# Moving the last background modulation half-sum from the first gated-conv product to the layer-norm stage, with its accumulators, tile order and waits

A Trainium2 kernel in raw Bass, reviewed for correctness before it was run.

## The reference

~~~python
import jax, jax.numpy as jnp
from jax import lax
import numpy as np
D_MODEL = 1024
BATCH = 1
SEQ = 128
DEPTH = 2
DEC_BATCH = 1
DEC_SEQ = 512
PAST_LEN = 128
GRID_W = 64
N_MIXERS = 2
N_MLA = (DEPTH + 1) // 2
N_CONV = DEPTH // 2
N_HEADS = 8
Q_LORA = 512
KV_LORA = 256
QK_NOPE = 128
QK_ROPE = 64
QK_DIM = QK_NOPE + QK_ROPE
V_DIM = 128
ROPE_THETA = 10000.0
CONV_WIDTH = 31
CONV_PAD = (CONV_WIDTH - 1) // 2
D_FF = ((8 * D_MODEL // 3 + 255) // 256) * 256
Q_BLOCK = 128
EPS = 1e-6
kernel_name = "hybrid_mla_conformer_diffusion_step"
def rms_norm(x, g):
    xf = x.astype(jnp.float32)
    y = xf * lax.rsqrt(jnp.mean(xf * xf, axis=-1, keepdims=True) + EPS)
    return (y * g.astype(jnp.float32)).astype(x.dtype)
def layer_norm(x, g, b):
    xf = x.astype(jnp.float32)
    mu = jnp.mean(xf, axis=-1, keepdims=True)
    var = jnp.mean(jnp.square(xf - mu), axis=-1, keepdims=True)
    y = (xf - mu) * lax.rsqrt(var + EPS)
    return (y * g.astype(jnp.float32) + b.astype(jnp.float32)).astype(x.dtype)
def modulation(cond, w_mod, b_mod):
    m = jax.nn.silu(cond) @ w_mod + b_mod
    return jnp.split(m[..., None, :], 6, axis=-1)
def axial_rope_tables(T):
    rows = T // GRID_W
    t = jnp.arange(T)
    row = jnp.repeat(jnp.arange(rows), GRID_W).astype(jnp.float32)
    col = (t % GRID_W).astype(jnp.float32)
    ax = QK_ROPE // 2
    inv = 1.0 / (ROPE_THETA ** (jnp.arange(0, ax, 2, dtype=jnp.float32) / ax))
    ar = row[:, None] * inv[None, :]
    ac = col[:, None] * inv[None, :]
    cos = jnp.concatenate([jnp.cos(ar), jnp.cos(ar), jnp.cos(ac), jnp.cos(ac)], axis=-1)
    sin = jnp.concatenate([jnp.sin(ar), jnp.sin(ar), jnp.sin(ac), jnp.sin(ac)], axis=-1)
    return cos, sin
def apply_rope(x, cos, sin):
    nope, pe = x[..., :QK_NOPE], x[..., QK_NOPE:].astype(jnp.float32)
    r1, r2, c1, c2 = jnp.split(pe, 4, axis=-1)
    rot = jnp.concatenate([-r2, r1, -c2, c1], axis=-1)
    pe = pe * cos[None, :, None, :] + rot * sin[None, :, None, :]
    return jnp.concatenate([nope, pe.astype(x.dtype)], axis=-1)
def mla_compress(h, w_dq, q_norm, w_uq, w_dkv, kv_norm, q_hn):
    B, T, _ = h.shape
    cq = rms_norm(h @ w_dq, q_norm)
    q = rms_norm((cq @ w_uq).reshape(B, T, N_HEADS, QK_DIM), q_hn)
    kv = h @ w_dkv
    ckv = rms_norm(kv[..., :KV_LORA], kv_norm)
    kpe = kv[..., KV_LORA:]
    return q, ckv, kpe
def mla_expand(ckv, kpe, w_ukv, k_hn):
    B, T, _ = ckv.shape
    kvu = (ckv @ w_ukv).reshape(B, T, N_HEADS, QK_NOPE + V_DIM)
    k_nope, v = kvu[..., :QK_NOPE], kvu[..., QK_NOPE:]
    k_pe = jnp.broadcast_to(kpe[:, :, None, :], (B, T, N_HEADS, QK_ROPE))
    k = rms_norm(jnp.concatenate([k_nope, k_pe], axis=-1), k_hn)
    return k, v
def block_attention(q, k, v):
    B, T, H, Dk = q.shape
    nb = T // Q_BLOCK
    qb = q.reshape(B, nb, Q_BLOCK, H, Dk).transpose(1, 0, 2, 3, 4)
    scale = Dk ** -0.5
    def one_block(qblk):
        s = jnp.einsum('bqhd,bkhd->bhqk', qblk, k).astype(jnp.float32) * scale
        p = jax.nn.softmax(s, axis=-1).astype(v.dtype)
        return jnp.einsum('bhqk,bkhd->bqhd', p, v)
    o = lax.map(one_block, qb)
    return o.transpose(1, 0, 2, 3, 4).reshape(B, T, H * V_DIM)
def conformer_conv(h, w_pw1, b_pw1, w_dw, b_dw, ln_g, ln_b, w_pw2, b_pw2):
    a = h @ w_pw1 + b_pw1
    g = a[..., :D_MODEL] * jax.nn.sigmoid(a[..., D_MODEL:])
    y = lax.conv_general_dilated(
        g, w_dw[:, None, :].astype(g.dtype), window_strides=(1,),
        padding=[(CONV_PAD, CONV_PAD)], dimension_numbers=('NWC', 'WIO', 'NWC'),
        feature_group_count=D_MODEL) + b_dw
    y = jax.nn.silu(layer_norm(y, ln_g, ln_b))
    return y @ w_pw2 + b_pw2
def swiglu(h, w_gate, w_up, w_down):
    return (jax.nn.silu(h @ w_gate) * (h @ w_up)) @ w_down
def setup_inputs(seed: int = 0) -> dict:
    key = jax.random.key(seed)
    ks = iter(jax.random.split(key, 64))
    f32 = jnp.float32
    def w(shape, fan_in, mult=1.0):
        return jax.random.normal(next(ks), shape, f32) * (mult * fan_in ** -0.5)
    def gain(shape):
        return 1.0 + 0.02 * jax.random.normal(next(ks), shape, f32)
    def bias(shape):
        return 0.01 * jax.random.normal(next(ks), shape, f32)
    D = D_MODEL
    return {
        "x_prompt": jax.random.normal(next(ks), (BATCH, SEQ, D), f32),
        "x_sample": jax.random.normal(next(ks), (DEC_BATCH, DEC_SEQ, D), f32),
        "cache_ckv": jax.random.normal(next(ks), (DEC_BATCH, N_MLA, PAST_LEN, KV_LORA), f32),
        "cache_kpe": jax.random.normal(next(ks), (DEC_BATCH, N_MLA, PAST_LEN, QK_ROPE), f32),
        "c": jax.random.normal(next(ks), (DEC_BATCH, D), f32),
        "c_ctx": jax.random.normal(next(ks), (D,), f32),
        "w_mod": w((DEPTH, D, 6 * D), D, 0.5),
        "b_mod": bias((DEPTH, 6 * D)),
        "norm_mix": gain((DEPTH, D)),
        "norm_ffn": gain((DEPTH, D)),
        "mla_w_dq": w((N_MLA, D, Q_LORA), D),
        "mla_q_norm": gain((N_MLA, Q_LORA)),
        "mla_w_uq": w((N_MLA, Q_LORA, N_HEADS * QK_DIM), Q_LORA),
        "mla_w_dkv": w((N_MLA, D, KV_LORA + QK_ROPE), D),
        "mla_kv_norm": gain((N_MLA, KV_LORA)),
        "mla_w_ukv": w((N_MLA, KV_LORA, N_HEADS * (QK_NOPE + V_DIM)), KV_LORA),
        "mla_q_hnorm": gain((N_MLA, QK_DIM)),
        "mla_k_hnorm": gain((N_MLA, QK_DIM)),
        "mla_w_o": w((N_MLA, N_HEADS * V_DIM, D), N_HEADS * V_DIM),
        "conv_w_pw1": w((N_CONV, D, 2 * D), D),
        "conv_b_pw1": bias((N_CONV, 2 * D)),
        "conv_w_dw": w((N_CONV, CONV_WIDTH, D), CONV_WIDTH),
        "conv_b_dw": bias((N_CONV, D)),
        "conv_ln_g": gain((N_CONV, D)),
        "conv_ln_b": bias((N_CONV, D)),
        "conv_w_pw2": w((N_CONV, D, D), D),
        "conv_b_pw2": bias((N_CONV, D)),
        "ffn_w_gate": w((DEPTH, D, D_FF), D),
        "ffn_w_up": w((DEPTH, D, D_FF), D),
        "ffn_w_down": w((DEPTH, D_FF, D), D_FF),
    }
def reference(x_prompt, x_sample, cache_ckv, cache_kpe, c, c_ctx,
              w_mod, b_mod, norm_mix, norm_ffn,
              mla_w_dq, mla_q_norm, mla_w_uq, mla_w_dkv, mla_kv_norm, mla_w_ukv,
              mla_q_hnorm, mla_k_hnorm, mla_w_o,
              conv_w_pw1, conv_b_pw1, conv_w_dw, conv_b_dw, conv_ln_g, conv_ln_b,
              conv_w_pw2, conv_b_pw2,
              ffn_w_gate, ffn_w_up, ffn_w_down):
    xp = x_prompt
    xs = x_sample
    cos, sin = axial_rope_tables(xs.shape[1])
    new_ckv, new_kpe = [], []
    for l in range(DEPTH):
        sh1_c, sc1_c, g1_c, sh2_c, sc2_c, g2_c = modulation(c_ctx, w_mod[l], b_mod[l])
        sh1_s, sc1_s, g1_s, sh2_s, sc2_s, g2_s = modulation(c, w_mod[l], b_mod[l])
        hp = rms_norm(xp, norm_mix[l]) * (1.0 + sc1_c) + sh1_c
        hs = rms_norm(xs, norm_mix[l]) * (1.0 + sc1_s) + sh1_s
        j = l // N_MIXERS
        if l % N_MIXERS == 0:
            args = (mla_w_dq[j], mla_q_norm[j], mla_w_uq[j], mla_w_dkv[j],
                    mla_kv_norm[j], mla_q_hnorm[j])
            qp, ckv_p, kpe_p = mla_compress(hp, *args)
            kp, vp = mla_expand(ckv_p, kpe_p, mla_w_ukv[j], mla_k_hnorm[j])
            op = block_attention(qp, kp, vp) @ mla_w_o[j]
            new_ckv.append(ckv_p)
            new_kpe.append(kpe_p)
            qs, ckv_s, kpe_s = mla_compress(hs, *args)
            qs = apply_rope(qs, cos, sin)
            ks_, vs_ = mla_expand(ckv_s, kpe_s, mla_w_ukv[j], mla_k_hnorm[j])
            ks_ = apply_rope(ks_, cos, sin)
            kc, vc = mla_expand(cache_ckv[:, j], cache_kpe[:, j], mla_w_ukv[j], mla_k_hnorm[j])
            os_ = block_attention(qs, jnp.concatenate([kc, ks_], axis=1),
                                  jnp.concatenate([vc, vs_], axis=1)) @ mla_w_o[j]
        else:
            cargs = (conv_w_pw1[j], conv_b_pw1[j], conv_w_dw[j], conv_b_dw[j],
                     conv_ln_g[j], conv_ln_b[j], conv_w_pw2[j], conv_b_pw2[j])
            op = conformer_conv(hp, *cargs)
            os_ = conformer_conv(hs, *cargs)
        xp = xp + g1_c * op
        xs = xs + g1_s * os_
        hp = rms_norm(xp, norm_ffn[l]) * (1.0 + sc2_c) + sh2_c
        hs = rms_norm(xs, norm_ffn[l]) * (1.0 + sc2_s) + sh2_s
        xp = xp + g2_c * swiglu(hp, ffn_w_gate[l], ffn_w_up[l], ffn_w_down[l])
        xs = xs + g2_s * swiglu(hs, ffn_w_gate[l], ffn_w_up[l], ffn_w_down[l])
    state_ckv = jnp.stack(new_ckv, axis=1)
    state_kpe = jnp.stack(new_kpe, axis=1)
    return (xp, xs, state_ckv, state_kpe)
_drawn_inputs = setup_inputs
def setup_inputs(seed=0):
    import zlib
    import numpy as np
    out = dict(_drawn_inputs(seed))
    spreads = {}
    factors = {'cache_ckv': 6.065,
     'cache_kpe': 8.0,
     'b_mod': 4.171,
     'norm_mix': 2.968,
     'norm_ffn': 6.611,
     'mla_q_norm': 8.0,
     'mla_kv_norm': 2.949,
     'mla_q_hnorm': 8.0,
     'mla_k_hnorm': 8.0,
     'conv_b_pw1': 64.0,
     'conv_b_dw': 52.423,
     'conv_ln_g': 64.0,
     'conv_ln_b': 64.0,
     'conv_b_pw2': 64.0}
    for name, (base, spread) in spreads.items():
        noise = np.random.default_rng([zlib.crc32(name.encode()), seed]).standard_normal(out[name].shape)
        drawn = base * np.exp(spread * noise) if base else spread * noise
        out[name] = __import__('jax').numpy.asarray(drawn.astype(out[name].dtype))
    for name, factor in factors.items():
        out[name] = (out[name] * factor).astype(out[name].dtype)
    return out
~~~

## The kernel before

This version passed the check below.

Parts that the change does not touch are left out, as marked.

~~~python
from contextlib import ExitStack
import numpy as np
import concourse.bass as bass
from concourse import mybir
P = 128
F32 = mybir.dt.float32
F32R = mybir.dt.float32r
I32 = mybir.dt.int32
ALU = mybir.AluOpType
ACT = mybir.ActivationFunctionType
CTX, LAT = 128, 512
TOK = CTX + LAT
PAST = 128
KEYS = CTX + PAST + LAT
D = 1024
KT = D // P
HALF = TOK // 2
HEADS, NOPE, ROPE, VD = 8, 128, 64, 128
QK = NOPE + ROPE
QL, KVL = 512, 256
QLT, KVT = QL // P, KVL // P
FF = 2816
FT = FF // P
TAPS, PAD = 31, 15
GRID_W = 64
THETA = 10000.0
EPS = 1e-6
RUN = CTX + PAD + LAT
GPW = RUN + 2 * PAD + 3
PE_TAPS = (11, 8, 7, 7, 7, 7, 10, 19)
ACT_TAPS = 3
TAPS_BEHIND = 12
TAP0 = tuple(sum(PE_TAPS[:i]) for i in range(KT))
CHALF = (RUN + 1) // 2
DIAG_SLOTS = 15
QT = TOK // P
NKT = KEYS // P
DOWN_K = (8, 8, 6)
HW = TOK + 4
SHIFTS = HALF + 2
FIRST_ACTS = (0, 3)
FIRST_SCALED = (0, 4)
HID_SLOTS = 10
UNIT = 2048
SEGS = ((0, CTX, 0), (CTX, TOK, 1))
PSEGS = ((0, 0, CTX, 0, 0), (0, CTX, HALF, CTX, 1), (1, 0, HALF, HALF, 1))
CSEGS = ((0, 0, CTX, 0), (0, CTX + PAD, CHALF, CTX), (1, 0, RUN - CHALF, CHALF - PAD))
# ... lines 48 to 68 left out
COLG = 32
GROUPS = P // COLG
N_ROWS = 6
ROW_SLOTS = 4
RB_STEP = 0
GLU_RB_STEP = KT - 1
EARLY_DIAGS = 8
FIRST_DIAGS = 6
SHIFT_DIAGS = 12
MIDWAY = 4
FIRST_BG = 5
LOW_BY_DMA = 2
SUM_BY_DMA = 6
SHIFT_TAP = 6
CENTRE_BY_DMA = 2
EARLY = 2
N_HALF = 2 * (12 - FIRST_BG)
BG_SLOTS = 6
BGW_ROUND = N_HALF * KT % BG_SLOTS
HOLD = 12
BG_CATCH_UP = 4
# ... lines 90 to 97 left out
LAST_DOWN = (1, len(DOWN_K) - 1)
N_VEC = 18
Y_GROUPS = ((0, 4), (4, 7), (7, 8))
def tile_order():
    o = [("x", t) for t in range(QT)] + ["vec"]
    o += [("stat", "mix0"), ("turn", "mix0"), ("rb", "mix0"), ("mrow", 0), ("mods", 0), ("mrow", 1), ("mods", 1)]
    o += [("dkv", 0), ("dkv", 1), "late", ("dkv", 2), ("stat", "ck"), ("dq", 0), ("rb", "ck"), "kpstat", ("dq", 1), "kprot"]
    o += [("dq", 2), "ctxout", ("dq", 3), ("kn", 0), ("stat", "cq"), ("pe", 0), ("vt", 0), ("rot", 0), ("qn", 0), ("v", 0)]
    even = lambda h, n: [(n, h)] if h % 2 == 0 else []
    o += [("hsum", 0), ("hst", 0), ("s", 0, 0), ("rk", 0), ("s", 0, 1)]
    for h in range(HEADS):
        more = h + 1 < HEADS
        rows = h < N_ROWS
        o += [("s", h, t) for t in range(0 if h else 2, 2)]
        if h and h - 1 < N_ROWS:
# ... lines 113 to 117 left out
        if more:
            o += [("hsum", h + 1), *even(h + 1, "rot")]
        o += [("pt", h, t) for t in range(3, QT)] + [("ma", h, 0)] * rows + [("o", h, 0)]
        if more:
            o += [("hst", h + 1)]
        o += [("o", h, 1), ("o", h, 2)]
        if more:
            o += [("v", h + 1), ("rk", h + 1)] + [("ma", h, 1)] * rows
    o += [("wo", m) for m in range(KT)]
    def ffn(l):
        r = [("stat", f"ffn{l}"), ("gate", l, 0), ("rb", f"ffn{l}"), ("gate", l, 1), ("up", l, 0), ("up", l, 1)]
        for step, (kind, a, _) in enumerate(ffn_steps()):
            mh, mh2 = [[("mh", j)] if j is not None else [] for j in bg_sums(l, step)]
            if kind == "pair":
                r += [("gate", l, a), ("gate", l, a + 1), *mh, ("up", l, a), *mh2, ("up", l, a + 1)] if a else []
            else:
                r += [("down", l, a, 0), *mh]
                for m in range(1, KT):
                    r += [("down", l, a, m)] + ([("y", m - 1)] if (l, a) == LAST_DOWN else [])
        return r
    o += ffn(0) + [("stat", "mix1"), ("a", 0), ("rb", "mix1"), ("mh", N_HALF - 1), ("b", 0)]
    for i in range(1, KT):
        o += [("a", i), ("b", i), ("cv", i - 1)]
    o += ["shift", ("cv", KT - 1)]
    o += [("srow", "ln"), ("stat", "ln"), ("turn", "ln"), "mu", ("rb", "ln")] + [("pw2", m) for m in range(KT)] + ffn(1)
    o += [("y", KT - 1)]
    return {n: i for i, n in enumerate(o)}
def ffn_steps():
    steps, f = [], 0
    for c, n in enumerate(DOWN_K):
        end = sum(DOWN_K[:c + 1])
# ... lines 149 to 153 left out
def program(nc, x_prompt, x_sample, cache_ckv, cache_kpe, c, c_ctx, w_mod, b_mod, norm_mix, norm_ffn,
            w_dq, q_norm, w_uq, w_dkv, kv_norm, w_ukv, q_hn, k_hn, w_o, w_pw1, b_pw1, w_dw, b_dw,
            ln_g, ln_b, w_pw2, b_pw2, w_gate, w_up, w_down, y_prompt, y_sample, new_ckv, new_kpe):
    T = tile_order()
# ... lines 158 to 161 left out
    with ctx:
# ... lines 163 to 170 left out
        R_X, R_HH, R_HL = region(KT * TOK * 4), region(KT * HW * 4), region(KT * HW * 4)
        R_HID = region(2 * HID_SLOTS * TOK * 4)
        R_RAW, R_WH, R_WL = region(2 * UNIT * 4), region(2 * UNIT * 4), region(2 * UNIT * 4)
        R_MOD = region(2 * 1024 * 4)
        R_T = [region(TOK * 4) for _ in range(8)]
        R_P, R_PE = region(4 * TOK * 4 + CTX * 4), region(2 * TOK * 4)
        X = sb("X", [P, KT, TOK], R_X)
        HH = sb("HH", [P, KT, HW], R_HH, F32R)
        HL = sb("HL", [P, KT, HW], R_HL, F32R)
        HIDH = sb("HIDH", [P, HID_SLOTS, TOK], R_HID, F32R)
        HIDL = sb("HIDL", [P, HID_SLOTS, TOK], R_HID + HID_SLOTS * TOK * 4, F32R)
        RAW = sb("RAW", [P, 2, UNIT], R_RAW)
        WH = sb("WH", [P, 2, UNIT], R_WH, F32R)
        WL = sb("WL", [P, 2, UNIT], R_WL, F32R)
        mods_at = [[R_HH, R_HH + 4096, R_HL, R_HL + 4096, R_MOD, R_MOD + 4096, R_RAW + UNIT * 4, R_RAW + UNIT * 4 + 4096],
                   [R_HID + 20480 + 4096 * i for i in range(7)] + [R_P + 6144]]
        MODS = [[sb(f"MODS{h}_{k}", [P, 2, 512], at) for k, at in enumerate(row)] for h, row in enumerate(mods_at)]
        MROW = sb("MROW", [P, 512], R_T[5])
        MODA = [sb(f"MODA{i}", [P, 512], (R_WH, R_WL)[i // 2] + (i % 2 * UNIT + 1536) * 4) for i in range(ROW_SLOTS)]
        MROWA = sb("MROWA", [P, 512], R_HH + 7 * TOK * 4)
        BGW = [sb(f"BGW{i}", [P, 512], R_MOD + 2048 * i if i < 4 else R_P + 8192 + 2048 * (i - 4)) for i in range(BG_SLOTS)]
        BGACC = [sb(f"BGACC{i}", [P, 2, 512], R_P + 4096 * i) for i in range(2)]
        SQ = [sb(f"SQ{i}", [P, TOK], R_T[i]) for i in range(2)]
        TMP = [sb(f"TMP{i}", [P, TOK], R_T[2 + i]) for i in range(2)]
        ACTV = [sb(f"ACTV{i}", [P, TOK], R_T[4 + i]) for i in range(2)]
        SCALED = [TMP[0], TMP[1], SQ[0]]
        SUM = sb("SUM", [P, TOK], R_T[6])
        RSTD = sb("RSTD", [P, TOK], R_T[7])
        XSQ = [sb(f"XSQ{t}", [P, KT, P], R_T[0] + 4096 * t) for t in range(QT)]
        MIXROW = sb("MIXROW", [P, TOK], R_T[0])
        XROWS = sb("XROWS", [P, QT, D], R_HID)
        CROWS = sb("CROWS", [P, KVL + P], R_P)
        TAPROWS = sb("TAPROWS", [TAPS, D], R_P + 2048)
        CQH = sb("CQH", [P, QLT, TOK], R_HID, F32R)
        CQL = sb("CQL", [P, QLT, TOK], R_HID + 10240, F32R)
        CKH = sb("CKH", [P, KVT, KEYS], R_HID + 20480, F32R)
        CKL = sb("CKL", [P, KVT, KEYS], R_HID + 26624, F32R)
        KPH = sb("KPH", [P, KEYS], R_HID + 32768, F32R)
        KPL = sb("KPL", [P, KEYS], R_HID + 35840, F32R)
        VH = sb("VH", [P, NKT, VD], R_HID + 38912, F32R)
        VL = sb("VL", [P, NKT, VD], R_HID + 41984, F32R)
        KNH = sb("KNH", [P, KEYS], R_HID + 45056, F32R)
        KNL = sb("KNL", [P, KEYS], R_HID + 48128, F32R)
        CKRAW = sb("CKRAW", [P, KVT, TOK], R_P)
        KPSQ = sb("KPSQ", [P, KEYS], R_P + 5120)
        ROPET = sb("ROPET", [P, LAT], R_P + 8192)
        KPRAW = sb("KPRAW", [P, KEYS], R_PE)
        ROPEQ = sb("ROPEQ", [P, LAT], R_T[6] + KEYS * 4)
        RK = sb("RK", [P, KEYS], R_T[6])
        KSQ = sb("KSQ", [P, KEYS], R_T[0])
        HROW = sb("HROW", [P, 3 * P], R_T[0])
        VT = sb("VT", [P, KEYS], R_T[6])
        QNH = sb("QNH", [P, TOK], R_T[4], F32R)
        QNL = sb("QNL", [P, TOK], R_T[5], F32R)
        QP = [sb(f"QP{i}", [P, TOK], R_PE + i * TOK * 4, F32R) for i in range(2)]
        PROB = sb("PROB", [P, 4, TOK], R_P)
        PROBC = sb("PROBC", [P, CTX], R_P + 4 * TOK * 4)
        O = sb("O", [P, HEADS, TOK], R_HH)
        PTH = sb("PTH", [P, 2, 5, 256], R_HL, F32R)
        PTL = sb("PTL", [P, 2, 5, 256], R_HL + 10240, F32R)
        OH = sb("OH", [P, HEADS, TOK], R_HID, F32R)
        OL = sb("OL", [P, HEADS, TOK], R_HID + 20480, F32R)
        COS = sb("COS", [P, LAT], R_MOD)
        SIN = sb("SIN", [P, LAT], R_MOD + LAT * 4)
        QSQ, PEG = TMP[1], TMP[0]
        PEGH = sb("PEGH", [P, TOK], R_HH + 6 * TOK * 4, F32R)
        PEGL = sb("PEGL", [P, TOK], R_T[2], F32R)
        PESQ = sb("PESQ", [P, TOK], R_MOD + 5376)
        CKOUT = sb("CKOUT", [P, KVL + ROPE], R_MOD + 4096)
        PTCH = sb("PTCH", [P, CTX], R_T[0] + 4096, F32R)
        PTCL = sb("PTCL", [P, CTX], R_T[0] + 4608, F32R)
        DIAGN = sb("DIAGN", [P, QT, P], R_T[4])
        DIAGK = [sb(f"DIAGK{t}", [P, P], (R_RAW + UNIT * 4 + 1536 * 4, R_T[0] + KEYS * 4)[t // 4] + t % 4 * P * 4) for t in range(NKT)]
        ROWS = sb("ROWS", [P, P], R_PE + 3072)
        ROWS2 = sb("ROWS2", [NV2, P], R_PE + 3584)
        GP = [sb(f"GP{i}", [P, GPW], R_HID + 20480 + 2752 * i) for i in range(2)]
        WTH = sb("WTH", [P, KT, TAPS], R_HID + 30720, F32R)
        WTL = sb("WTL", [P, KT, TAPS], R_HID + 31744)
        GPH = [sb(f"GPH{i}", [P, GPW], R_HID + 32768 + 2752 * i, F32R) for i in range(2)]
        GPL = [sb(f"GPL{i}", [P, GPW], R_HID + 38272 + 2752 * i, F32R) for i in range(2)]
        YACC = [sb(f"YACC{i}", [P, RUN], R_HID + 43776 + 2688 * i) for i in range(2)]
        ZACC = [sb(f"ZACC{i}", [P, RUN], R_T[0] + 2624 * i) for i in range(2)]
        ZTAP = [sb(f"ZTAP{i}", [P, RUN], (R_T[0] + 5248, R_HID + 26048)[i]) for i in range(ACT_TAPS - 1)]
        WPART = sb("WPART", [P, TOK], R_T[2])
        TDH = sb("TDH", [P, DIAG_SLOTS, P], R_P, F32R)
        TDL = sb("TDL", [P, DIAG_SLOTS, P], R_P + 8192, F32R)
        Y = sb("Y", [P, KT, TOK], R_HID)
        SH = sb("SH", [P, KT, TOK], R_HID, F32R)
        SL = sb("SL", [P, KT, TOK], R_HID + KT * TOK * 4, F32R)
        LNQ = [sb(f"LNQ{i}", [P, TOK], R_HL + i * TOK * 4) for i in range(KT)]
        SHIFT, OFFSET = [sb(n, [P, TOK], R_HH + i * TOK * 4) for i, n in enumerate(("SHIFT", "OFFSET"))]
        SEVENS = sb("SEVENS", [P, P], R_HH + 2 * TOK * 4)
        PAIRS = [sb(f"PAIRS{g}", [P, P], R_HH + 2 * TOK * 4 + 512 * (g + 1)) for g in range(2)]
        LNROW = sb("LNROW", [P, 2, 3 * P], R_T[0])
        YROWS = sb("YROWS", [P, QT, D], R_HH)
# ... lines 266 to 271 left out
        EYE = small("EYE", [P, P])
        ROT = small("ROT", [P, P])
        ONES = small("ONES", [P, P])
        VT1 = small("VT1", [P, P])
        VT2 = small("VT2", [P, NV2])
        WTAP = small("WTAP", [P, KT, TAPS])
        SC = small("SC", [P, KT, COLG])
        PICK = small("PICK", [P, 2])
        PICK2 = small("PICK2", [P, 2, 2])
        MODV = small("MODV", [P, 2, 2, 48])
        EPSV = MODV[:, 1, 0, 0:12]
        GAIN = small("GAIN", [P, 2, 2, 2, KT])
        GB = small("GB", [P, 2, KT])
        GQK = small("GQK", [P, 1])
        BIAS0 = small("BIAS0", [P, 2, 2])
        RS = small("RS", [P, 4, 12])
        KPSS = small("KPSS", [P, 12])
        RQ = [small(f"RQ{i}", [P, 6]) for i in range(2)]
        LNSS = small("LNSS", [P, QT])
        HST = small("HST", [P, 12])
# ... lines 292 to 296 left out
        PS = ctx.enter_context(nc.psum_tensor("PS", [P, 8, 512], F32))
        sems = {}
        def sem(name):
            if name not in sems:
                sems[name] = ctx.enter_context(nc.semaphore(name))
# ... lines 302 to 376 left out
        U = {u[0]: i for i, u in enumerate(units)}
# ... lines 378 to 382 left out
        LAST = {"dq": lambda n: ("dq", n[1] + 1), "dkv": lambda n: ("dkv", min(n[1] + 1, KVT)),
# ... lines 384 to 399 left out
        FIRST = {"ffn0": 0, "mix1": 1, "ffn1": 2}
        APPLY = {"mix0": 0, "ffn0": 1, "mix1": 2, "ln": 3, "ffn1": 4}
# ... lines 402 to 459 left out
        def _(pool):
# ... lines 461 to 480 left out
            def half_rows(i):
                j, k = divmod(i, KT)
                l, c0 = divmod(FIRST_BG * D + j * 512, 6 * D)
                pool.dma_start(BGW[i % BG_SLOTS][:], w_mod[l, k * P:(k + 1) * P, c0:c0 + 512]).then_inc(bgw_landed[i % BG_SLOTS], 16)
            for i in range(BG_SLOTS - 1):
                half_rows(i)
            for i in range(N_HALF * KT):
                j, k = divmod(i, KT)
                if i:
                    pool.wait_ge(sem("bgw_used"), i)
                if i + BG_SLOTS - 1 < N_HALF * KT:
                    half_rows(i + BG_SLOTS - 1)
                if k == 0 and j >= 2:
                    filled(pool, ("mh", j - 2))
                pool.wait_ge(sem("bgw_scaled"), i + 1)
                acc, w = BGACC[j % 2][:, 1, :], BGW[i % BG_SLOTS][:]
                if k == 0:
                    ins = nc.gpsimd.tensor_copy(acc, w)
                else:
                    ins = nc.gpsimd.tensor_tensor(acc, acc, w, ALU.add)
                ins.then_inc(sem("bgw_used"), 1)
            def unit_low(i):
                u = U[("glu", 0)] + i
                pool.wait_ge(sem("unit_negated"), i - LOW_BY_DMA + 1)
                pool.dma_start(WL[:, u % 2, :], RAW[:, u % 2, :], accum_op=ALU.add).then_inc(glu_low[u % 2], 16)
            def gated_low(i):
# ... lines 507 to 543 left out
            for i in range(CENTRE_BY_DMA, KT):
                if i < KT - 1:
                    pool.wait_ge(sem("sq_made"), SQ_BASE["ln"] + (i + 2 if i < KT - 2 else 1))
                else:
                    pool.wait_ge(sem("last_squared"), 1)
# ... lines 549 to 551 left out
        def _(pe):
# ... lines 553 to 570 left out
            def unit_begin(name):
# ... lines 572 to 575 left out
                return WH[:, s, :], WL[:, s, :]
            def unscaled(name, w, a, wait, between, used=None):
                ps = begin(name)
                o = [ps[:, 0, 0:HALF], ps[:, 1, 0:SHIFTS]]
# ... lines 580 to 612 left out
                        if k == KT - 1:
                            ins.then_inc(mm_done, 1)
                        if between is not None:
                            between(k, j)
            def half_sum(j, c):
                if 0 <= c < 4:
                    if c == 0:
                        pe.wait_ge(sem("bgw_used"), KT * (j + 1))
                        begin(("mh", j))
                    ps = tile2(("mh", j))
                    for s in range(2):
                        ins = mm(ps[:, 0, 2 * c + s:2 * c + s + 1], BGACC[j % 2][:, s, c * P:(c + 1) * P], ONES[:, 0:1],
                                 start=True, stop=True)
                    if c == 3:
                        ins.then_inc(mm_done, 1)
            def hold_clock(ps, steps):
                for _ in range(steps):
                    mm(ps[:, 1, 384:512], EYE[:], ONES[:], start=True, stop=True)
            def stat(n, before=0, after=0):
                ps = begin(("stat", n))
                hold_clock(ps, before)
                pe.wait_ge(sem("sq_added"), NORMS[n])
                for t in range(QT):
                    ins = mm(ps[:, 0, t:t + 1], SUM[:, t * P:(t + 1) * P], ONES[:, 0:1], start=True, stop=True)
                ins.then_inc(mm_done, 1)
                hold_clock(ps, after)
                return ps
            def spread(name, diags, first):
                ps = begin(name)
                for t, d in enumerate(diags):
                    pe.wait_ge(sem("diag_ready"), first + t + 1)
                    ins = mm(flat(ps)[:, t * P:(t + 1) * P], ONES[:], d, start=True, stop=True)
                ins.then_inc(mm_done, 1)
            diagn = [DIAGN[:, t, :] for t in range(QT)]
# ... lines 647 to 649 left out
            for t in range(QT):
                ps = begin(("x", t))
                if t == 0:
                    hold_clock(ps, HOLD)
                pe.wait_ge(x_landed[t], 16)
                for k in range(KT):
# ... lines 656 to 736 left out
            hold_clock(turn_first(), HOLD + 2)
            h_wait = lambda n: (lambda k: pe.wait_ge(sem("h_ready"), KT * n + k + 1))
            def first_wait(k):
                if k == 0:
# ... lines 741 to 755 left out
            def rotate_keys():
                ps = begin("kprot")
                pe.wait_ge(sem("kpg_ready"), 1)
                mm(ps[:, 0, :], ROT[:], KPSQ[:, KEYS - LAT:KEYS], start=True, stop=True).then_inc(mm_done, 1)
            def cache_rows():
                ps = begin("ctxout")
# ... lines 762 to 780 left out
            def rotate_queries(h):
                if h % 2 == 0:
                    ps = begin(("rot", h))
                    was_read(pe, ("pe", h))
                    mm(ps[:, 0, :], ROT[:], PEG[:, CTX:TOK], start=True, stop=True).then_inc(mm_done, 1)
            def head_sums(h):
                lo, hi = (0, ROPE) if h % 2 == 0 else (ROPE, P)
# ... lines 788 to 832 left out
            def scores(h, t):
# ... lines 834 to 843 left out
                ins.then_inc(mm_done, 1)
            def turn(h, t):
                ps = begin(("pt", h, t))
                pe.wait_ge(sem("prob_ready"), QT * h + t + 1)
# ... lines 848 to 944 left out
            for m in range(0, KT, 2):
                w = unit_begin(("wo", m))
                if m == 0:
                    pair([("wo", 0), ("wo", 1)], w, OH, OL, lambda k: pe.wait_ge(sem("o_split"), k + 1), done=EARLY)
                    continue
                for j in range(2):
                    product(("wo", m + j), w, j * P, KT, 256, OH, OL).then_inc(mm_done, 1)
            def g_wait(n):
                return lambda k: pe.wait_ge(sem("g_ready"), KT * FIRST[n] + k + 1)
            def ffn(l):
                n = f"ffn{l}"
                w = unit_begin(("gate", l, 0))
                unscaled(("gate", l, 0), w, 0, g_wait(n), lambda k: stat(n) if k == 3 else None)
                unscaled(("gate", l, 1), w, P, g_wait(n), lambda k: spread(("rb", n), diagn, DIAGS[n]) if k == RB_STEP else None,
                         sem("g_used"))
                for step, (kind, a, f0) in enumerate(ffn_steps()):
                    sums = bg_sums(l, step)
                    if kind == "pair":
                        for g in ("gate", "up"):
# ... lines 964 to 966 left out
                            if a == 0:
                                pair([(g, l, 0), (g, l, 1)], w, HH, HL, h_wait(APPLY[f"ffn{l}"]))
                                continue
                            for j in range(2):
                                part = None
                                if g == "up" and sums[j] is not None:
                                    part = lambda k: half_sum(sums[j], k - (KT - 5))
                                product((g, l, a + j), w, j * P, KT, 256, HH, HL, between=part).then_inc(mm_done, 1)
                    else:
                        for m in range(0, KT, 2):
                            w = unit_begin(("down", l, a, m))
                            for j in range(2):
                                summing = l == 0 and m + j == 1
                                ps = begin(("down", l, a, m + j))
                                for k in range(DOWN_K[a]):
# ... lines 982 to 988 left out
                                    if summing and k < DOWN_K[a] - 1:
                                        half_sum(step - 1, k - (DOWN_K[a] - 5))
                                ins.then_inc(mm_done, 1)
                                if (l, a) == LAST_DOWN and m + j:
                                    output_rows(m + j - 1)
            def output_rows(k):
# ... lines 995 to 998 left out
                ins.then_inc(mm_done, 1)
            ffn(0)
            def glu_root(k):
                if k == 3:
                    stat("mix1")
                if k == GLU_RB_STEP:
                    spread(("rb", "mix1"), diagn, DIAGS["mix1"])
            def glu_sums(k):
                half_sum(N_HALF - 1, k - 2)
            def first_mean():
                ps = begin("shift")
                pe.wait_ge(sem("y_summed"), 16 * SUM_BY_DMA)
                for i in range(2):
                    ins = mm(ps[:, i, 0:HALF], ONES[:], SUM[:, i * HALF:(i + 1) * HALF], start=True, stop=True)
                ins.then_inc(mm_done, 1)
            def conv(i):
# ... lines 1015 to 1028 left out
                        ins.then_inc(sem("tap_used"), 1)
                ins.then_inc(mm_done, 1)
            for i in range(KT):
                w = unit_begin(("glu", i))
                if i == 0:
                    unscaled(("a", 0), w, 0, g_wait("mix1"), glu_root)
                    unscaled(("b", 0), w, P, g_wait("mix1"), glu_sums, sem("g_used"))
                    continue
                if i == 1:
                    pair([("a", 1), ("b", 1)], w, HH, HL, h_wait(APPLY["mix1"]))
                    conv(0)
                    continue
                for j, n in enumerate(("a", "b")):
# ... lines 1042 to 1045 left out
            halves3 = (slice(0, 3 * P), slice(2 * P, TOK))
            means, rows = begin(("srow", "ln")), begin(("stat", "ln"))
            def square_sums(k):
                for g in range(GROUPS):
                    m = k + g // 2
                    if m < KT - 2:
                        pe.wait_ge(sem("sq_made"), SQ_BASE["ln"] + m + 2)
                    elif m == KT - 1:
                        pe.wait_ge(sem("last_squared"), 1)
                    ins = mm(rows[COLG * g:COLG * (g + 1), 0, 0:3 * P], ONES[:, 0:COLG], LNQ[m][:, halves3[g % 2]],
                             start=(k == 0), stop=(k == KT - 4))
                return ins
            pe.wait_ge(sem("sevens_set"), 1)
            pe.wait_ge(sem("sq_added"), NORMS["mu"])
            for g in range(GROUPS):
                mm(means[COLG * g:COLG * (g + 1), 0, 0:3 * P], (ONES, SEVENS)[g // 2][:, 0:COLG], (SUM, SHIFT)[g // 2][:, halves3[g % 2]],
                   start=True, stop=g >= 2)
            square_sums(0)
            square_sums(2)
            pe.wait_ge(sem("last_shifted"), 1)
            for g in range(2):
                ins = mm(means[COLG * g:COLG * (g + 1), 0, 0:3 * P], ONES[:, 0:COLG], Y[:, KT - 1, halves3[g]], start=False, stop=True)
            ins.then_inc(mm_done, 1)
            square_sums(KT - 2)
            square_sums(KT - 4).then_inc(mm_done, 1)
            ps = begin(("turn", "ln"))
            for b, n in ((1, ("srow", "ln")), (0, ("stat", "ln"))):
                was_read(pe, n)
                for i in range(3):
                    ins = tr(ps[:, b, i * P:(i + 1) * P], LNROW[:, b, i * P:(i + 1) * P], EYE[:])
                ins.then_inc(sem("means_turned") if b else mm_done, 1)
            mean = begin("mu")
            pe.wait_ge(sem("pairs_made"), 2)
            for i in range(2):
                ins = mm(mean[:, i, 0:HALF], PAIRS[i][:], LNROW[:, 1, i * COLG * 2:i * COLG * 2 + HALF], start=True, stop=True)
            ins.then_inc(mm_done, 1)
            hold_clock(rows, HOLD - 4)
            spread(("rb", "ln"), diagn, DIAGS["ln"])
            hold_clock(rows, HOLD)
            for m in range(0, KT, 2):
                w = unit_begin(("pw2", m))
                if m == 0:
                    pair([("pw2", 0), ("pw2", 1)], w, SH, SL, h_wait(APPLY["ln"]))
                    continue
                for j in range(2):
                    product(("pw2", m + j), w, j * P, KT, 256, SH, SL).then_inc(mm_done, 1)
            ffn(1)
            output_rows(KT - 1)
        @block.scalar
        def _(act):
            A = nc.scalar.activation
# ... lines 1097 to 1126 left out
            def apply(norm, l, half, between=None):
                for k in range(KT):
                    act.wait_ge(sem("t_ready"), KT * APPLY[norm] + k + 1)
                    if norm in FIRST:
                        if k < KT - 1:
                            act.wait_ge(sem("g_used"), (KT - 1) * FIRST[norm] + k + 1)
                        else:
                            filled(act, ("b", 0) if norm == "mix1" else ("gate", l, 1))
# ... lines 1135 to 1173 left out
            filled(act, ("stat", "mix0"))
            A(MIXROW[:], flat(tile2(("stat", "mix0")))[:, 0:TOK], ACT.Copy).then_inc(free_of(("stat", "mix0")), 1)
            spread_copy(("rb", "mix0"), RSTD, QT)
            filled(act, ("mrow", 0))
# ... lines 1178 to 1340 left out
            def first_gates(l):
                for j in range(2):
# ... lines 1343 to 1345 left out
                    ins.then_inc(sem("first_act"), 1)
            def ffn(l):
                n = f"ffn{l}"
                round_units(U[("up", l, 0)])
# ... lines 1350 to 1353 left out
                for step, (kind, a, f0) in enumerate(ffn_steps()):
                    rows = bg_steps(l, step)
                    if kind == "pair":
# ... lines 1357 to 1368 left out
                        for j in range(2):
                            was_read(act, ("up", l, a + j))
                            A(HIDH[:, (a + j) % HID_SLOTS, :], TMP[j][:], ACT.Copy).then_inc(sem("hid_hi"), 1)
                            half_scale(rows[2 + j])
                    else:
                        for m in range(KT):
                            if m % 2 == 0:
                                round_units(U[("down", l, a, m)] + 1)
                            if l == 0 and a == len(DOWN_K) - 1:
                                was_read(act, ("down", l, a, m))
                                square("mix1", m, X[:, m, :])
                                if m == KT - 2:
                                    A(WTH[:], WTAP[:], ACT.Copy).then_inc(sem("wth_ready"), 1)
                                gained("mix1", m, 1, 0)
                            half_scale(1 if l == 0 and not (a == len(DOWN_K) - 1 and m == KT - 1) else 0)
                            if (l, a) == LAST_DOWN and m:
                                output_copy(m - 1)
            def output_copy(k):
# ... lines 1387 to 1390 left out
                ins.then_inc(free_of(n), 1)
            ffn(0)
            round_units(U[("glu", 1)])
            def tap_diagonals(i, first=0, end=TAPS):
                for j in range(first, min(end, PE_TAPS[i])):
                    n = TAP0[i] + j
                    if n >= DIAG_SLOTS:
                        tap_done(act, n - DIAG_SLOTS)
                    A(TDH[:, n % DIAG_SLOTS, :], EYE[:], ACT.Copy, scale=WTH[:, i, j:j + 1].bitcast(F32))
                    A(TDL[:, n % DIAG_SLOTS, :], EYE[:], ACT.Copy, scale=WTL[:, i, j:j + 1]).then_inc(sem("tap_lo"), 1)
            def first_gate(k):
                if k >= 3:
                    filled(act, ("mh", N_HALF - 1))
                    tap_diagonals(0, EARLY_DIAGS + k - 3, EARLY_DIAGS + k - 2)
                if k == 1:
                    A(HST[:, 0:1], ONES[:, 0:1], ACT.Sigmoid)
                    first_copy(("b", 0), ACTV[0], 1, V2["b_pw1"] + KT)
                if k == MIDWAY + 1:
                    act.wait_ge(sem("first_scaled"), FIRST_SCALED[0] + 3)
                    for a, b, s in SEGS:
                        ins = A(ACTV[0][:, a:b], ACTV[0][:, a:b], ACT.Sigmoid, bias=BIAS0[:, 1, s:s + 1])
                    ins.then_inc(sem("first_act"), 1)
            act.wait_ge(sem("taps_split"), 1)
            act.wait_ge(sem("bgw_used"), N_HALF * KT - BGW_ROUND)
            tap_diagonals(0, 0, EARLY_DIAGS)
            half_scale(1)
            spread_copy(("rb", "mix1"), RSTD, QT)
            first_copy(("a", 0), SQ[1], 0, V2["b_pw1"])
            apply("mix1", 1, 0, first_gate)
            def gated(i):
                if i == 0:
# ... lines 1422 to 1482 left out
            filled(act, "mu")
            A(row2(OFFSET[:]), tile2("mu")[:, :, 0:HALF], ACT.Copy, scale=-1.0 / D).then_inc(free_of("mu"), 1)
            negated(KT - 1 + LOW_BY_DMA)
            spread_copy(("rb", "ln"), RSTD, QT)
            for k in range(KT):
                act.wait_ge(sem("t_ready"), KT * APPLY["ln"] + k + 1)
                if k >= 2:
                    act.wait_ge(sem("h_ready"), KT * APPLY["ln"] + k - 1)
                c0 = V2["ln_b"] + k
                A(ACTV[k % 2][:], SCALED[k % 3][:], ACT.Silu, bias=VT2[:, c0:c0 + 1]).then_inc(sem("swish"), 1)
# ... lines 1493 to 1503 left out
        def _(dve):
            V = nc.vector
# ... lines 1506 to 1596 left out
            def half_steps(steps):
                for i in range(n_bg[0], n_bg[0] + steps):
                    j, k = divmod(i, KT)
                    if k == 0 and j >= 2:
                        filled(dve, ("mh", j - 2))
                    dve.wait_ge(bgw_landed[i % BG_SLOTS], 16 * (i // BG_SLOTS + 1))
                    if k:
                        dve.wait_ge(sem("bgw_first"), i)
                    acc, w, c = BGACC[j % 2][:, 0, :], BGW[i % BG_SLOTS][:], SC[:, k, 0:1]
                    if k == 0:
                        ins = V.tensor_scalar(acc, w, c, None, ALU.mult)
                    else:
                        ins = V.scalar_tensor_tensor(out=acc, in0=w, scalar=c, in1=acc, op0=ALU.mult, op1=ALU.add)
                    ins.then_inc(sem("bgw_first"), 1)
                n_bg[0] += steps
            def mod_half(j):
                mod_read_chunk(("mh", j), FIRST_BG + j // 2, 4 * (j % 2), 4)
            def gain_low(norm, m, l, half):
                if m == 0:
# ... lines 1616 to 1661 left out
            link(V.memset(EPSV, EPS))
            V.memset(ONES[:], 1.0).then_inc(sem("ones_set"), 1)
            dve.wait_ge(sem("eye_landed"), 16)
            V.tensor_reduce(out=PICK[:], in_=EYE[:].rearrange("p (g c) -> p c g", g=GROUPS)[:, 0:2, :],
# ... lines 1666 to 1936 left out
            residuals(lambda m: ("wo", m), 0, 2, "ffn0")
            def ffn(l):
                n = f"ffn{l}"
                norm(n, D)
# ... lines 1941 to 2023 left out
            def taps(i, first, end):
                acc, g = YACC[i % 2], GP[i % 2]
                j0 = PE_TAPS[i] + (ACT_TAPS if i else 0)
                for j in range(j0 + first, min(j0 + end, TAPS)):
                    if i and j == j0:
                        dve.wait_ge(z_added[ACT_TAPS - 2], 16 * i)
                        if i >= 2:
                            dve.wait_ge(sem("y_joined"), 32 * (i - 1))
                    ins = V.scalar_tensor_tensor(out=acc[:], in0=g[:, j:j + RUN], scalar=WTAP[:, i, j:j + 1],
                                                 in1=ZACC[i % 2][:] if i and j == j0 else acc[:],
                                                 op0=ALU.mult, op1=ALU.add)
                    if j < TAPS - 1:
                        link(ins)
                    else:
                        ins.then_inc(sem("taps_added"), 1)
            gated(0)
            first_tap(0)
            mod_half(N_HALF - 1)
            gated_low(0)
            for i in range(KT):
                split_units(U[("glu", i)] + 2)
                n = TAPS - PE_TAPS[i] - (ACT_TAPS if i else 0)
                cut = 7 if i == KT - 2 else n - TAPS_BEHIND if i < KT - 1 else n
                taps(i, 0 if i else 1, cut)
# ... lines 2048 to 2072 left out
            for g in range(2):
                rows = EYE[:].rearrange("p (e g c) -> p g c e", e=2, g=2)[:, g, 0:1, :]
                link(V.tensor_reduce(out=LNSS[:, g:g + 1], in_=rows, op=ALU.add, axis=mybir.AxisListType.X))
                V.tensor_scalar(PAIRS[g][:], ONES[:], LNSS[:, g:g + 1], None, ALU.mult).then_inc(sem("pairs_made"), 1)
            n = ("turn", "ln")
            def token_sums(b):
# ... lines 2079 to 2093 left out
            inverse_root()
            was_read(dve, "mu")
            for k in range(CENTRE_BY_DMA):
                V.tensor_tensor(Y[:, k, :], Y[:, k, :], OFFSET[:], ALU.add).then_inc(y_centred[k], 16)
            was_read(dve, ("rb", "ln"))
            def ln_scale(k):
                dve.wait_ge(y_centred[k], 16)
# ... lines 2101 to 2106 left out
                        dve.wait_ge(sem("swish"), k - 1)
                    ln_scale(k + 1)
                n_part[0] += 1
                dve.wait_ge(sem("part_hi"), n_part[0])
                V.tensor_tensor(SL[:, k, :], ACTV[k % 2][:], SH[:, k, :].bitcast(F32), ALU.subtract).then_inc(sem("h_ready"), 1)
            n_t[0] += KT
            for k in range(KT):
                for a, b, s in SEGS:
                    ins = V.tensor_scalar(X[:, k, a:b], X[:, k, a:b], GB[:, s, k:k + 1], None, ALU.add)
                link(ins)
            residuals(lambda m: ("pw2", m), 1, 2, "ffn1")
            ffn(1)
_INS = ["x_prompt", "x_sample", "cache_ckv", "cache_kpe", "c", "c_ctx", "w_mod", "b_mod", "norm_mix", "norm_ffn",
        "mla_w_dq", "mla_q_norm", "mla_w_uq", "mla_w_dkv", "mla_kv_norm", "mla_w_ukv", "mla_q_hnorm", "mla_k_hnorm",
        "mla_w_o", "conv_w_pw1", "conv_b_pw1", "conv_w_dw", "conv_b_dw", "conv_ln_g", "conv_ln_b", "conv_w_pw2",
        "conv_b_pw2", "ffn_w_gate", "ffn_w_up", "ffn_w_down"]
_OUTS = [((1, CTX, D), "float32"), ((1, LAT, D), "float32"), ((1, 1, CTX, KVL), "float32"), ((1, 1, CTX, ROPE), "float32")]
def kernel(**inputs):
# ... lines 2125 to 2128 left out
    for name in _INS:
        a = np.ascontiguousarray(inputs[name])
        arrays[f"in_{name}"] = a
        args.append(nc.dram_tensor(f"in_{name}", a.shape, mybir.dt.from_np(a.dtype), kind="ExternalInput").ap())
    for i, (shape, dtype) in enumerate(_OUTS):
        args.append(nc.dram_tensor(f"out_{i}", shape, mybir.dt.from_np(np.dtype(dtype)), kind="ExternalOutput").ap())
# ... lines 2135 to 2138 left out
~~~

## The change

The column sums of the last modulation half feed only the final feed-forward gate, so they need not sit inside the first gated product. The last accumulation step now writes to two retired weight slots, BGLAST, which leaves the old accumulators free for the tap diagonals. The TensorEngine then does the sums after the layer-norm mean, where it would otherwise only run clock-holding matmuls. VectorE reads the result just before the conv residual.

~~~diff
--- before.py
+++ after.py
@@ -134,13 +134,13 @@
                 r += [("down", l, a, 0), *mh]
                 for m in range(1, KT):
                     r += [("down", l, a, m)] + ([("y", m - 1)] if (l, a) == LAST_DOWN else [])
         return r
-    o += ffn(0) + [("stat", "mix1"), ("a", 0), ("rb", "mix1"), ("mh", N_HALF - 1), ("b", 0)]
+    o += ffn(0) + [("stat", "mix1"), ("a", 0), ("rb", "mix1"), ("b", 0)]
     for i in range(1, KT):
         o += [("a", i), ("b", i), ("cv", i - 1)]
     o += ["shift", ("cv", KT - 1)]
-    o += [("srow", "ln"), ("stat", "ln"), ("turn", "ln"), "mu", ("rb", "ln")] + [("pw2", m) for m in range(KT)] + ffn(1)
+    o += [("srow", "ln"), ("stat", "ln"), ("turn", "ln"), "mu", ("mh", N_HALF - 1), ("rb", "ln")] + [("pw2", m) for m in range(KT)] + ffn(1)
     o += [("y", KT - 1)]
     return {n: i for i, n in enumerate(o)}
 def ffn_steps():
     steps, f = [], 0
@@ -189,8 +189,9 @@
         MODA = [sb(f"MODA{i}", [P, 512], (R_WH, R_WL)[i // 2] + (i % 2 * UNIT + 1536) * 4) for i in range(ROW_SLOTS)]
         MROWA = sb("MROWA", [P, 512], R_HH + 7 * TOK * 4)
         BGW = [sb(f"BGW{i}", [P, 512], R_MOD + 2048 * i if i < 4 else R_P + 8192 + 2048 * (i - 4)) for i in range(BG_SLOTS)]
         BGACC = [sb(f"BGACC{i}", [P, 2, 512], R_P + 4096 * i) for i in range(2)]
+        BGLAST = [sb(f"BGLAST{s}", [P, 512], R_MOD + 2048 * ((N_HALF * KT - 2 + s) % BG_SLOTS)) for s in range(2)]
         SQ = [sb(f"SQ{i}", [P, TOK], R_T[i]) for i in range(2)]
         TMP = [sb(f"TMP{i}", [P, TOK], R_T[2 + i]) for i in range(2)]
         ACTV = [sb(f"ACTV{i}", [P, TOK], R_T[4 + i]) for i in range(2)]
         SCALED = [TMP[0], TMP[1], SQ[0]]
@@ -496,9 +497,9 @@
                 acc, w = BGACC[j % 2][:, 1, :], BGW[i % BG_SLOTS][:]
                 if k == 0:
                     ins = nc.gpsimd.tensor_copy(acc, w)
                 else:
-                    ins = nc.gpsimd.tensor_tensor(acc, acc, w, ALU.add)
+                    ins = nc.gpsimd.tensor_tensor(acc if i < N_HALF * KT - 1 else BGLAST[1][:], acc, w, ALU.add)
                 ins.then_inc(sem("bgw_used"), 1)
             def unit_low(i):
                 u = U[("glu", 0)] + i
                 pool.wait_ge(sem("unit_negated"), i - LOW_BY_DMA + 1)
@@ -615,14 +616,15 @@
                         if between is not None:
                             between(k, j)
             def half_sum(j, c):
                 if 0 <= c < 4:
+                    rows = [BGACC[j % 2][:, s, :] if j < N_HALF - 1 else BGLAST[s][:] for s in range(2)]
                     if c == 0:
                         pe.wait_ge(sem("bgw_used"), KT * (j + 1))
                         begin(("mh", j))
                     ps = tile2(("mh", j))
                     for s in range(2):
-                        ins = mm(ps[:, 0, 2 * c + s:2 * c + s + 1], BGACC[j % 2][:, s, c * P:(c + 1) * P], ONES[:, 0:1],
+                        ins = mm(ps[:, 0, 2 * c + s:2 * c + s + 1], rows[s][:, c * P:(c + 1) * P], ONES[:, 0:1],
                                  start=True, stop=True)
                     if c == 3:
                         ins.then_inc(mm_done, 1)
             def hold_clock(ps, steps):
@@ -1002,10 +1004,8 @@
                 if k == 3:
                     stat("mix1")
                 if k == GLU_RB_STEP:
                     spread(("rb", "mix1"), diagn, DIAGS["mix1"])
-            def glu_sums(k):
-                half_sum(N_HALF - 1, k - 2)
             def first_mean():
                 ps = begin("shift")
                 pe.wait_ge(sem("y_summed"), 16 * SUM_BY_DMA)
                 for i in range(2):
@@ -1031,9 +1031,9 @@
             for i in range(KT):
                 w = unit_begin(("glu", i))
                 if i == 0:
                     unscaled(("a", 0), w, 0, g_wait("mix1"), glu_root)
-                    unscaled(("b", 0), w, P, g_wait("mix1"), glu_sums, sem("g_used"))
+                    unscaled(("b", 0), w, P, g_wait("mix1"), lambda k: None, sem("g_used"))
                     continue
                 if i == 1:
                     pair([("a", 1), ("b", 1)], w, HH, HL, h_wait(APPLY["mix1"]))
                     conv(0)
@@ -1078,9 +1078,11 @@
             pe.wait_ge(sem("pairs_made"), 2)
             for i in range(2):
                 ins = mm(mean[:, i, 0:HALF], PAIRS[i][:], LNROW[:, 1, i * COLG * 2:i * COLG * 2 + HALF], start=True, stop=True)
             ins.then_inc(mm_done, 1)
-            hold_clock(rows, HOLD - 4)
+            for c in range(4):
+                half_sum(N_HALF - 1, c)
+            hold_clock(rows, 2)
             spread(("rb", "ln"), diagn, DIAGS["ln"])
             hold_clock(rows, HOLD)
             for m in range(0, KT, 2):
                 w = unit_begin(("pw2", m))
@@ -1399,11 +1401,11 @@
                     A(TDH[:, n % DIAG_SLOTS, :], EYE[:], ACT.Copy, scale=WTH[:, i, j:j + 1].bitcast(F32))
                     A(TDL[:, n % DIAG_SLOTS, :], EYE[:], ACT.Copy, scale=WTL[:, i, j:j + 1]).then_inc(sem("tap_lo"), 1)
             def first_gate(k):
                 if k >= 3:
-                    filled(act, ("mh", N_HALF - 1))
+                    act.wait_ge(sem("bgw_used"), N_HALF * KT)
                     tap_diagonals(0, EARLY_DIAGS + k - 3, EARLY_DIAGS + k - 2)
-                if k == 1:
+                if k == 2:
                     A(HST[:, 0:1], ONES[:, 0:1], ACT.Sigmoid)
                     first_copy(("b", 0), ACTV[0], 1, V2["b_pw1"] + KT)
                 if k == MIDWAY + 1:
                     act.wait_ge(sem("first_scaled"), FIRST_SCALED[0] + 3)
@@ -1602,12 +1604,14 @@
                     dve.wait_ge(bgw_landed[i % BG_SLOTS], 16 * (i // BG_SLOTS + 1))
                     if k:
                         dve.wait_ge(sem("bgw_first"), i)
                     acc, w, c = BGACC[j % 2][:, 0, :], BGW[i % BG_SLOTS][:], SC[:, k, 0:1]
+                    if i == N_HALF * KT - 1:
+                        dve.wait_ge(sem("bgw_used"), i)
                     if k == 0:
                         ins = V.tensor_scalar(acc, w, c, None, ALU.mult)
                     else:
-                        ins = V.scalar_tensor_tensor(out=acc, in0=w, scalar=c, in1=acc, op0=ALU.mult, op1=ALU.add)
+                        ins = V.scalar_tensor_tensor(out=acc if i < N_HALF * KT - 1 else BGLAST[0][:], in0=w, scalar=c, in1=acc, op0=ALU.mult, op1=ALU.add)
                     ins.then_inc(sem("bgw_first"), 1)
                 n_bg[0] += steps
             def mod_half(j):
                 mod_read_chunk(("mh", j), FIRST_BG + j // 2, 4 * (j % 2), 4)
@@ -2037,9 +2041,8 @@
                     else:
                         ins.then_inc(sem("taps_added"), 1)
             gated(0)
             first_tap(0)
-            mod_half(N_HALF - 1)
             gated_low(0)
             for i in range(KT):
                 split_units(U[("glu", i)] + 2)
                 n = TAPS - PE_TAPS[i] - (ACT_TAPS if i else 0)
@@ -2109,8 +2112,9 @@
                 n_part[0] += 1
                 dve.wait_ge(sem("part_hi"), n_part[0])
                 V.tensor_tensor(SL[:, k, :], ACTV[k % 2][:], SH[:, k, :].bitcast(F32), ALU.subtract).then_inc(sem("h_ready"), 1)
             n_t[0] += KT
+            mod_half(N_HALF - 1)
             for k in range(KT):
                 for a, b, s in SEGS:
                     ins = V.tensor_scalar(X[:, k, a:b], X[:, k, a:b], GB[:, s, k:k + 1], None, ALU.add)
                 link(ins)
~~~

## The check

The check is the build for the chip, then a run in the instruction-level simulator with its race detector on. The run must end, and the outputs must be finite and agree with the reference within bounds. The ways it can end:

A. it passes
B. a data race: two accesses to the same memory (SBUF, PSUM or DRAM) that nothing orders, a PSUM bank conflict among them
C. a semaphore race: a wait that different increments can meet, or an increment or clear that is not ordered with a wait and can change what the wait sees
D. deadlock or hang: instructions wait on each other for ever, whether the build finds the cycle, the simulator stops, or the run times out
E. NaN or inf turns up in an output or on the way
F. wrong values: finite, but they differ from the reference by more than the check allows
G. a read of memory that was never written or still holds another tile's data, or an access out of bounds
H. the build refuses the kernel: no space, an operand or instruction that the hardware rules do not allow, or a check of the builder such as low-precision accumulation
I. the chip stops the program with an error

## The review, before the run

**BGLAST placement.** N_HALF*KT is 112, so BGLAST[0] sits at slot 110 % 6 = 2 and BGLAST[1] at slot 111 % 6 = 3, both in R_MOD. No load follows into either slot, because `half_rows` stops at item 111. The other visible R_MOD tensors (MODS, COS/SIN, PESQ, CKOUT) belong to earlier phases. Safe.

**Writes to BGLAST.**
- VectorE's item 111 overwrites BGW[2]. Its new wait `dve.wait_ge(sem("bgw_used"), i)` with i = 111 is met only after GpSimd has read item 110, which itself follows ScalarE's scaling of that slot.
- GpSimd's item 111 writes BGW[3] in place, after `bgw_scaled` reaches 112. VectorE's read of that slot should precede the scaling. Safe.

**Deadlock on the new wait.** Item 111 needs GpSimd's item 110, which needs ScalarE's scale at m = 6 of the last down product. That should depend only on VectorE work up to m = 6. The VectorE loop is hidden, so a small doubt remains.

**Tap diagonals over BGACC[1].** TDH slot 8 starts at R_P+4096. The new `act.wait_ge(sem("bgw_used"), N_HALF * KT)` covers GpSimd's last read and, through the scaling, VectorE's. The TensorEngine now reads BGLAST for j = 13, so dropping the wait on `("mh", 13)` is sound. The earlier wait of 108 still covers BGW[4] and BGW[5] under TDL.

**Completion counts.** `mm_done` now rises for mu, mh 13, then rb ln, which matches the new list. In the first gated product the order stat, a, rb, b also matches.

**Freeing mh 13.** VectorE frees it after the SL loop. That loop needs no pw2 result, so the later pw2 tile that reuses the slot can wait without a cycle.

**Consumer.** Chunk 5 + 6 = 11 is the second gate of layer 1, used only by the ffn1 residual. The later read is early enough.

**`first_copy` at k = 2.** It still precedes the MIDWAY + 1 sigmoid. VectorE's matching position is hidden, but is probably near MIDWAY.

**PSUM slots: the place that deserves the least trust.** PS has 8 banks and every tile takes two (`ps[:, 0, ...]`, `ps[:, 1, ...]`), so the tile order should rotate over four slots.

| tile | slot before | slot after |
|---|---|---|
| srow ln | s | s |
| stat ln (`rows`) | s+1 | s+1 |
| turn ln | s+2 | s+2 |
| mu | s+3 | s+3 |
| mh 13 | – | s |
| rb ln | s | **s+1** |
| pw2 0 | s+1 | s+2 |

`rows` still names the stat tile. After `spread(("rb", "ln"), diagn, DIAGS["ln"])` the code still runs `hold_clock(rows, HOLD)`. That is 12 matmuls into `ps[:, 1, 384:512]` of slot s+1.

Before, that slot was idle until pw2 0, which the TensorEngine itself writes next. Now it holds rb ln. `spread` writes five 128-column blocks, so token block 4 lies in columns 0:128 of bank 1.

ScalarE reads all five with `spread_copy(("rb", "ln"), RSTD, QT)` as soon as `mm_done` rises. The hold matmuls follow in the TensorEngine queue with no wait on that read. So the TensorEngine writes and ScalarE reads the same bank on all quadrants, with nothing ordering them.

The columns differ, but the Trainium skill's PSUM page says a different address in the same bank and quadrant still collides. Elsewhere the filler avoids this: `stat` puts its results in bank 0 and holds in bank 1. The `hold_clock(rows, 2)` before the spread is harmless.

**Numerics.** The hold matmuls do not overwrite rb's columns. `start=True` clears bits, not data, and nothing accumulates there afterwards. If the detector compared only bytes, the values would stand and the run would pass.

A 21%, B 65%, C 2%, D 5%, E 1%, F 3%, G 1%, H 1%, I 1%.

Forecast: B.

## The result

The version failed with a data race.

~~~text
PsumBankConflict: PSUM bank conflict (core 0): Activation READ(PS) and the earlier PE WRITE(PS) both use PSUM bank 3, partitions 0-31, and nothing orders them: the earlier instruction is PE instruction #7019 and engine Activation is only synchronized with PE instructions through #7009. Two engines may not access one 2048-byte PSUM bank within the same 32-partition quadrant at the same time, reads included and whether or not their bytes overlap (here partitions 0-127 on PE and 0-127 on Activation): the bank is one single-ported RAM per partition and the hardware does not arbitrate. On trn2 the NEFF runs to completion and NRT reports TRAINIUM_NC_ERROR_TYPE_PSUM_COLLISION (NRT_EXEC_COMPLETED_WITH_ERR, code 1004), a colliding read can return corrupted data and a colliding Activation or DVE write is mostly dropped; measured for every pairing of a PE write, an Activation read or write and a DVE read or write in one block, clean across quadrants and across banks. Order the two with a semaphore wait, or put them on different banks. (neuron-cc's scheduler fences such pairs, in a pass concourse does not run; Tile serializes the accesses to each PSUM bank.)
Prior Instruction I-9147 :  PE Matmult out=[dt.float32@PS_set+1920:[[4096, 128], [1, 128]]] in=[dt.float32@ONES_190_set:[[128, 128], [1, 128]], dt.float32@EYE_188_set:[[128, 128], [1, 128]]] start_tensor_calc=True stop_tensor_calc=True tile_size=(128, 128) tile_position=(0, 0) 
Current Instruction I-14484 : ACT Activation wait:S[mm_done]>=338 out=[dt.float32@RSTD_96_set:[[640, 128], [1, 640]]] in=[dt.float32@PS_set+1024:[[4096, 128], [1, 640]], 0, 1, 0] func=ActivationFunctionType.Copy  update:S[tile_read1]++1
~~~

## The repair

A later version passed the same check. Against the failing version:

~~~diff
--- before.py
+++ after.py
@@ -1075,21 +1075,21 @@
                     ins = tr(ps[:, b, i * P:(i + 1) * P], LNROW[:, b, i * P:(i + 1) * P], EYE[:])
                 ins.then_inc(sem("means_turned") if b else mm_done, 1)
             mean = begin("mu")
             pe.wait_ge(sem("pairs_made"), 2)
             for i in range(2):
                 ins = mm(mean[:, i, 0:HALF], PAIRS[i][:], LNROW[:, 1, i * COLG * 2:i * COLG * 2 + HALF], start=True, stop=True)
             ins.then_inc(mm_done, 1)
             for c in range(4):
                 half_sum(N_HALF - 1, c)
-            hold_clock(rows, 2)
+            hold_clock(tile2(("mh", N_HALF - 1)), 2)
             spread(("rb", "ln"), diagn, DIAGS["ln"])
-            hold_clock(rows, HOLD)
+            hold_clock(tile2(("mh", N_HALF - 1)), HOLD)
             for m in range(0, KT, 2):
                 w = unit_begin(("pw2", m))
                 if m == 0:
                     pair([("pw2", 0), ("pw2", 1)], w, SH, SL, h_wait(APPLY["ln"]))
                     continue
                 for j in range(2):
                     product(("pw2", m + j), w, j * P, KT, 256, SH, SL).then_inc(mm_done, 1)
             ffn(1)
             output_rows(KT - 1)
~~~

## Why

**The lines.** The change moves `("mh", N_HALF - 1)` in the tile order from just before `("b", 0)` to between `"mu"` and `("rb", "ln")`. Two things then stand together: the new order, and the unchanged line `hold_clock(rows, HOLD)` after the spread. `rows` is the handle returned by `begin(("stat", "ln"))`, taken well before.

**The slots.** `PS` has eight banks of 512 words and each tile uses two, so tiles rotate over four slots. The tool's addresses fit this.
- The ScalarE read starts at `PS_set+1024`. It is 640 words long and updates `tile_read1`, so its tile is slot 1, banks 2 and 3.
- Counting along the order gives srow 0, stat 1, turn 2, mu 3, mh 13 in 0, rb in 1.
- In the version before, mh 13 stood in the first gated product, so the tiles from b 0 to mu each sat one slot further on. As many tiles precede rb in both versions, so rb was in slot 1 then too, but stat was in slot 2, which had no reader at that time.

**The order of events.**
1. `spread` writes five blocks of 128 columns into slot 1. Block 4 starts at column 512, so it lies in columns 0:128 of bank 3. The last matmul of the spread raises `mm_done`.
2. ScalarE waits for `mm_done` to reach 338, then `spread_copy(("rb", "ln"), RSTD, QT)` copies all 640 columns out of banks 2 and 3.
3. TensorE goes straight on to `hold_clock(rows, HOLD)`. Each of these 12 matmuls writes `ps[:, 1, 384:512]` of slot 1, which is word 1024 + 512 + 384 = 1920. This is the tool's `PS_set+1920`, in bank 3.

The 338 covers PE instructions through #7009. The holds come after that increment and carry none of their own, and TensorE does not wait for the copy. So the copy and the holds use bank 3 on all partitions with nothing to order them. The columns are disjoint, but the checker works by bank and 32-partition quadrant.

**The repair.** The line that removes the fault is the second one, which sends the 12 holds after the spread to `tile2(("mh", N_HALF - 1))`. That tile is slot 0. Its results are eight columns of bank 0, while the holds write bank 1. The next tiles are pw2 0 in slot 2, pw2 1 in slot 3 and pw2 2 in slot 0, so TensorE itself opens slot 0 next. VectorE may read mh 13 at the same moment, but from another bank. The hidden body of `mod_read_chunk` is taken to read bank 0 only, which the passing run supports. This is a cure: the holds no longer touch a bank that another engine may be reading at that time.

The first changed line, for the two holds before the spread, is not needed for this message. Those matmuls precede the spread in TensorE's program order, and the stat tile had been read by then (`was_read(pe, n)` before the transposes). It only keeps the two calls alike. No run of the second line alone is shown.

**Not settled.** The failing run stopped at this conflict, so it does not show whether the values would have agreed. The later pass shows that no other fault of the change stopped the check. The slot assignment code is left out above; the rotation is inferred from the order and fits the two addresses and `tile_read1`.

## On a chip

Yes, if the two accesses overlap in time: the Trainium skill's page "PSUM — Partial Sum Buffer" states that two engines in one bank and quadrant raise a collision error even at disjoint columns, and that a colliding read mostly returns wrong data, here the values going into `RSTD`. The tool message also names the collision, with code 1004, and says that a colliding read can return corrupted data; how often the copy and the holds would meet in this kernel is not shown.

## The review in hindsight

The review was right in letter and place. The step that decided it was to write out the slot table before and after the new tile, see rb move from `s` to `s+1` as counted from srow ln, and then ask who still held a handle to that slot: "`rows` still names the stat tile."

It then worked out that block 4 of the spread lies in bank 1 of the tile, the same bank as the filler's columns 384:512, and that no wait follows the spread. It also judged by bank and quadrant, where a comparison of columns would have ended in a pass. The addresses 1024 and 1920 in the tool's message bear out the slot and the bank, and #7019 against #7009 the missing order.

The rotation over four slots was an inference, since the assignment code is left out, and the review marked it as "should". It also separated the harmless `hold_clock(rows, 2)` before the spread from the harmful call after it, as the order of instructions confirms. One looseness shows: the table uses one `s` for both columns, but mh 13 was moved and not merely added, so srow ln through mu shift back by one slot while rb ln keeps its own. The positions relative to each other, on which the finding rests, are right.

## What to carry to other kernels

When a tile is inserted into a rotating PSUM order or moved within it, recompute the slot of every tile after the first place that changed, then search for old handles that are still written after their tile was released. Filler matmuls that only keep the clock up are real PSUM writes and must not share a bank and quadrant with another engine's unordered read or write. Compare by bank and quadrant, not by columns: disjoint columns of one bank still conflict in a shared quadrant. An increment on the last useful matmul orders nothing that TensorE issues after it.
